# A change to a kernel

A Trainium2 kernel in Tile. Each change is traced through the code before it is run; then its result is given, and at the end why.

## The inputs

From the reference program:

~~~python
D_MODEL = 2048
BATCH = 1
SEQ = 256
DEPTH = 1
GDN_HEADS = 8
GDN_HEAD_DIM = 128
GDN_WIDTH = GDN_HEADS * GDN_HEAD_DIM
GDN_CONV = 4
GDN_CHUNK = 64
MOBA_HEADS = 8
MOBA_HEAD_DIM = 128
MOBA_WIDTH = MOBA_HEADS * MOBA_HEAD_DIM
MOBA_BLOCK = 256
MOBA_TOPK = 3
MOBA_QBLOCK = 64
ROPE_THETA = 500000.0
ROPE_DIM = MOBA_HEAD_DIM // 4
D_FF = 5632
FFN_CONV = 3
NORM_EPS = 1e-6
NEG_INF = -1e30
IN_SPLITS = (3 * GDN_WIDTH, GDN_HEADS, GDN_HEADS, GDN_WIDTH, 3 * MOBA_WIDTH, D_MODEL, D_MODEL)
IN_DIM = sum(IN_SPLITS)
kernel_name = "hybrid_gdn_moba_convffn"
_drawn_inputs = setup_inputs
def setup_inputs(seed: int = 0) -> dict:
    key = jax.random.key(seed)
    ks = jax.random.split(key, 20)
    f32 = jnp.float32
    L = DEPTH
    def nrm(k, shape, scale):
        return jax.random.normal(k, shape, f32) * scale
    x = nrm(ks[0], (BATCH, SEQ, D_MODEL), 1.0)
    positions = jnp.broadcast_to(jnp.arange(SEQ, dtype=jnp.int32), (BATCH, SEQ))
    ln1 = 1.0 + nrm(ks[1], (L, D_MODEL), 0.02)
    w_in = nrm(ks[2], (L, D_MODEL, IN_DIM), D_MODEL ** -0.5)
    gdn_conv = nrm(ks[3], (L, GDN_CONV, 3 * GDN_WIDTH), GDN_CONV ** -0.5)
    gdn_a_log = jnp.log(jax.random.uniform(ks[4], (L, GDN_HEADS), f32, 1.0, 16.0))
    dt = jnp.exp(jax.random.uniform(ks[5], (L, GDN_HEADS), f32, math.log(1e-3), math.log(1e-1)))
    gdn_dt_bias = dt + jnp.log(-jnp.expm1(-dt))
    gdn_norm = 1.0 + nrm(ks[6], (L, GDN_HEAD_DIM), 0.02)
    w_branch_a = nrm(ks[7], (L, GDN_WIDTH, D_MODEL), GDN_WIDTH ** -0.5)
    w_branch_b = nrm(ks[8], (L, MOBA_WIDTH, D_MODEL), MOBA_WIDTH ** -0.5)
    w_out = nrm(ks[9], (L, D_MODEL, D_MODEL), D_MODEL ** -0.5)
    ln2 = 1.0 + nrm(ks[10], (L, D_MODEL), 0.02)
    w_up = nrm(ks[11], (L, D_MODEL, 2 * D_FF), D_MODEL ** -0.5)
    ffn_conv = nrm(ks[12], (L, FFN_CONV, 2 * D_FF), FFN_CONV ** -0.5)
    ffn_conv_bias = nrm(ks[13], (L, 2 * D_FF), 0.01)
    w_down = nrm(ks[14], (L, D_FF, D_MODEL), D_FF ** -0.5)
    final_norm = 1.0 + nrm(ks[15], (D_MODEL,), 0.02)
    return {"x": x, "positions": positions, "ln1": ln1, "w_in": w_in, "gdn_conv": gdn_conv,
            "gdn_a_log": gdn_a_log, "gdn_dt_bias": gdn_dt_bias, "gdn_norm": gdn_norm,
            "w_branch_a": w_branch_a, "w_branch_b": w_branch_b, "w_out": w_out, "ln2": ln2,
            "w_up": w_up, "ffn_conv": ffn_conv, "ffn_conv_bias": ffn_conv_bias,
            "w_down": w_down, "final_norm": final_norm}
def setup_inputs(seed=0):
    import zlib
    import numpy as np
    out = dict(_drawn_inputs(seed))
    spreads = {}
    factors = {'ln1': 4.473, 'gdn_norm': 8.0, 'ln2': 13.867, 'ffn_conv_bias': 27.179, 'final_norm': 7.54}
    for name, (base, spread) in spreads.items():
        noise = np.random.default_rng([zlib.crc32(name.encode()), seed]).standard_normal(out[name].shape)
        drawn = base * np.exp(spread * noise) if base else spread * noise
        out[name] = jnp.asarray(drawn.astype(out[name].dtype))
    for name, factor in factors.items():
        out[name] = (out[name] * factor).astype(out[name].dtype)
    return out
~~~

## The kernel

This version passes the check below. Parts that the changes do not touch are left out, as marked.

~~~python
import math
from contextlib import ExitStack, nullcontext
from fractions import Fraction
import numpy as np
import concourse.bass as bass
import concourse.tile as tile
from concourse import mybir
from concourse._compat import with_exitstack
F32 = mybir.dt.float32
F32R = mybir.dt.float32r
I32 = mybir.dt.int32
AF = mybir.ActivationFunctionType
ALU = mybir.AluOpType
AX = mybir.AxisListType
PSUM = bass.MemoryType.PSUM
P = 128
T = 256
D = 2048
KD = D // P
H = 8
KB = H
DFF = 5632
# ... lines 23 to 28 stand in the diff
KICKS = {"gate": (7,), "up": (1, 23)}
ATT_SCALE = 128 ** -0.5
CONST_FIELDS = [
    ("ident", 128), ("nm", 128), ("mb", 4 * 32), ("nm3", 3 * 128), ("invf", 1), ("rows", 160),
]
def const_array():
    c = {}
    i = np.arange(P)
    c["ident"] = np.eye(P)
    c["nm"] = np.where(i[None, :] >= i[:, None], 0.0, -1e30)
    c["mb"] = np.kron(np.eye(4), np.ones((32, 32)))
# ... lines 40 to 49 left out
def pi_parts(scale, n):
    out = []
    two_pi = Fraction("6.283185307179586476925286766559005768394338798750211641949889")
    rest = two_pi * Fraction(scale)
    for i in range(n - 1):
        e = math.floor(math.log2(float(rest))) - 11
        q = Fraction(2) ** e
        part = (rest // q) * q
        out.append(float(part))
        rest -= part
    out.append(float(np.float32(float(rest))))
    return out
@with_exitstack
# ... lines 63 to 69 stand in the diff
    def r3(t, b):
        return t.rearrange("p (a b) -> p a b", b=b)
    def mmg(ps, pairs, start=True, stop=True, **kw):
# ... lines 73 to 83 stand in the diff
        while len(made) < min(due[0], 2 * len(stream)):
            n, h = divmod(len(made), 2)
            if n > 1 and (n - 2, h) not in gone:
                return
            t = stream[n]
            if h == 0 and "raw" not in t:
                t["raw"] = fetch(t["src"])
            with tc.issue_after(t["after"]) if "after" in t else nullcontext():
                made.append(load_half(t["raw"], h, **t["how"]))
    taken = [0]
    def take():
        n = taken[0]
        taken[0] += 1
# ... lines 97 to 100 left out
    def main_mm(ps, a, b, start, stop):
        mark[0] = pe.matmul(ps, a, b, start=start, stop=stop, skip_group_check=True).ins
        passed[0] += b.free_size()
        if passed[0] >= 6144:
            due[0] = 2 * taken[0] + 3
            pump()
        spent[0] += 215 if b.free_size() > T else 108
        if spent[0] >= EVERY:
            spent[0] = 0
            tick()
    def low(hi, lo, src, eng=None):
        return (eng or dve).tensor_tensor(lo, src, hi.bitcast(F32), op=ALU.subtract)
    def split(hi, lo, src):
        highs.append(act.copy(hi, src))
# ... lines 115 to 119 left out
    def halves(at, into=None):
        return into or [wpool.tile([P, HALF + 64], F32R, name=t, tag=t, bufs=4)[:, at:at + HALF] for t in ("wh", "wl")]
    def fetch(src):
        raw = wpool.tile([P, 2048], F32, name="wraw", tag="wraw", bufs=3)
        sp.dma_start(raw, src)
        return raw
    def load_w(src, into=(None, None), piece=HALF, raw=None, at=0):
        raw = raw or fetch(src)
        return [load_half(raw, h, piece, at, into[h]) for h in range(2)]
    def load_half(raw, h, piece=HALF, at=0, into=None):
        wh, wl = halves(at, into)
        for o in range(0, HALF, piece):
            lows.append(split(wh[:, o:o + piece], wl[:, o:o + piece], raw[:, h * HALF + o:h * HALF + o + piece]))
# ... lines 133 to 138 left out
    ones = keep.tile([P, P], F32, name="ones")
    pool.memset(ones, 1.0)
    epst = keep.tile([P, 1], F32, name="epst")
    act.activation(epst, ones[:, 0:1], AF.Identity, scale=EPS)
    pst = [None, None, None]
    class Parts:
        def __init__(self, pool, kt, name, turned=0, **kw):
            self.kt = kt
            self.flat = pool.tile([P, kt * 2 * T + turned * (64 + len(TURNED) * T)], F32R, name=name, **kw)
            self.all = self.flat[:, :kt * 2 * T].rearrange("p (k s t) -> p k s t", s=2, t=T)
# ... lines 149 to 155 left out
    def psum_pools(mm, sd):
# ... lines 157 to 159 left out
        pst[0] = pst[2].enter_context(tc.tile_pool(name="ps_mm", bufs=mm, space=PSUM, reuse_waits="tile"))
        pst[1] = pst[2].enter_context(tc.tile_pool(name="ps_sd", bufs=sd, space=PSUM, reuse_waits="tile"))
# ... lines 162 to 166 left out
    def block(ps, j, nw, x, kt, k0=0, k1=None, turn=False):
        n, w = nw
        for k in range(k0, k1 or kt):
            o = (k + (j * kt if kt == H else 0)) * P
            wh, wl = cut(w, o, P)
            for w_, a in ((wh, 0), (wh, 1), (wl, 0)):
                main_mm(ps[:, j], w_, x.one(k, a, turn), j == k == a == 0 and w_ is wh,
                        k == kt - 1 and w_ is wl)
            if (o + P) % HALF == 0:
                gone.add((n, o // HALF))
    def chunk(x, kt, name, steps=((0, 0, None), (1, 0, None)), c=None):
        ps = mmt("ps_" + name)
        ws = {}
        if kt == H:
            ws = dict.fromkeys(range(2), take())
        if c in KICKS.get(name, ()):
            ws[0] = take()
            idle = sdt("kick")
            for _ in range(3):
                pe.matmul(idle[:, :P], ws[0][1][0][0][:, :P], x.one(0, 0)[:, :P], start=True, stop=True)
        for j, k0, k1 in steps:
            if j not in ws:
                ws[j] = take()
            block(ps, j, ws[j], x, kt, k0, k1, bool(again) and name in ("gdn", "z", "moba"))
        return ps
    def join(dst, ps, r):
        with tc.high_priority():
            dve.tensor_tensor(dst, ps, r, op=ALU.mult)
    def scaled(xv, lnv, k, x, eng=None):
        for j in range(xv.shape[1]):
            if eng is dve:
                dve.tensor_scalar(x.one(k + j, 0), xv[:, j, :], lnv[:, k + j:k + j + 1], None, op0=ALU.mult)
            else:
                act.activation(x.one(k + j, 0), xv[:, j, :], AF.Identity, scale=lnv[:, k + j:k + j + 1])
            dve.scalar_tensor_tensor(x.one(k + j, 1), xv[:, j, :], lnv[:, k + j:k + j + 1],
                                     x.one(k + j, 0).bitcast(F32), op0=ALU.mult, op1=ALU.subtract)
    def rstd(parts, tp, name, r=None):
        ps = sdt(name)[:, :T]
        mmg(ps, [(ones, t) for t in parts])
        r = r or tp.tile([P, T], F32, name=name)
        act.activation(r, ps, AF.Sqrt, bias=epst, scale=1.0 / D)
        dve.reciprocal(r, r)
# ... lines 209 to 212 left out
    hp = hst.enter_context(tc.tile_pool(name="hp", bufs=1, side="right"))
    hc = Parts(hp, KD, "hc", 1, tag="hc")
    gts = [keep.tile([P, 2, T], F32, name=f"gt{c}") for c in range(2)]
    front = ExitStack()
    fk = front.enter_context(tc.tile_pool(name="fk", bufs=1))
    n1 = ExitStack()
    g = n1.enter_context(tc.tile_pool(name="n1", bufs=1, side="right"))
    first = g.tile([P, 16 + KD * 6 * P], F32, name="first")
    ln1f = first[:, :16]
    xw = first[:, 16:].rearrange("p (k n) -> p k n", k=KD)
    xs, ws = xw[:, :, :T], xw[:, :, T:]
    steps = [(k, k + 1) for k in range(6)] + [(k, k + 2) for k in range(6, KD, 2)]
    for a, e in steps:
# ... lines 226 to 228 left out
        sp.dma_start(first[:, o[0]:o[1]], w_first[:, o[0]:o[1]])
    sp.dma_start(vc, vec)
    warm = sdt("warm")
    for _ in range(10):
        pe.matmul(warm[:, :P], ones, ones, start=True, stop=True)
# ... lines 234 to 236 left out
    for a, e in steps:
# ... lines 238 to 240 left out
        scaled(xs[:, a:e], ln1f, a, hc, None if a else dve)
        lows.append(split(*wv, ws[:, a:e]))
        for t, x_ in ((0, 0), (0, 1), (1, 0)):
            for k in range(a, e):
                for b in range(4):
                    pe.matmul(ps_two[b // 2][:, b % 2], wv[t][:, k - a, b * P:(b + 1) * P], hc.one(k, x_),
                              start=(k == t == x_ == b % 2 == 0), stop=(k == KD - 1 and t == 1), skip_group_check=True)
        if e in (8, 12, 16):
            i = e // 4 - 2
            with tc.issue_after(highs[-1].ins):
                act.activation(sq[i], xs[:, 4 * i:4 * i + 4], AF.Square)
        if e == 14:
            with tc.issue_after(lows[-1].ins):
                dve.tensor_tensor(sq[0], sq[0], sq[1], op=ALU.add)
    with tc.issue_after(highs[-1].ins):
        act.activation(sq[3], xs[:, 12:], AF.Square)
    ps_q0, ps_k0 = ps_two
    wbd = g.tile([P, KD, 16], F32, name="wbd")
    sp.dma_start(wbd, w_bd)
    bd = fk.tile([16, 2], F32, name="bd")
    sp.dma_start(bd, bdv)
    cwv = fk.tile([P, 24, 4], F32, name="cwv")
    sp.dma_start(cwv, convw)
    csize = sum(n for _, n in CONST_FIELDS)
    ct = fk.tile([P, csize], F32, name="ct")
    sp.dma_start(ct, cst)
# ... lines 267 to 271 left out
    with tc.issue_after(lows[-1].ins):
        for t in (sq[2], sq[3]):
            dve.tensor_tensor(sq[0], sq[0], t, op=ALU.add)
        dve.tensor_tensor(sq[0][:, 0:2], sq[0][:, 0:2], sq[0][:, 2:4], op=ALU.add)
        summed = dve.tensor_tensor(sq[0][:, 0], sq[0][:, 0], sq[0][:, 1], op=ALU.add)
    with tc.issue_after(highs[-1].ins):
        for k in TURNED:
            act.copy(hc.one(k, 1, True), hc.one(k, 1).bitcast(F32))
    again.append(True)
    dve.tensor_tensor(wbd, wbd, ln1f[:, :, None].to_broadcast([P, KD, 16]), op=ALU.mult)
    s = sdt("ps_bd")[:, :T]
    for k in range(KD):
        o = k % 4 * 32
        pe.matmul(s[o:o + 16], wbd[:, k, :], xs[:, k], start=(k < 4), stop=(k >= KD - 4), skip_group_check=True)
    psr = sdt("R1")[:, :T]
    pe.matmul(psr, ones, sq[0][:, 0, :], start=True, stop=True)
    R1 = fk.tile([P, T], F32, name="R1")
    rooted = act.activation(R1, psr, AF.Sqrt, bias=epst, scale=1.0 / D)
    turned_over = dve.reciprocal(R1, R1)
    R1b = both(R1)
    def pair(w, i):
        return [w[2 * i], w[2 * i + 1]]
    def tiles(srcs, **how):
        for t in srcs:
            stream.append({"src": t, "how": how})
    def values(gr):
        tiles([w_mv[2 * gr + q] for q in range(4)], at=PLACE["v"])
    for gr in range(4):
        for a in range(0 if gr else 2, 4):
            tiles(pair(w_gdn, 4 * gr + a), at=24)
        if gr == 3:
            values(2)
        for a in range(2):
            tiles(pair(w_moba, 2 * gr + a), at=24)
        if gr == 0:
            values(0)
    stream[0]["after"] = summed.ins
    stream[1]["after"] = turned_over.ins
    for c in range(16):
        tiles(pair(w_gate, c), at=24)
    for c in range(8):
        tiles([w_ba[c], w_bb[c]], at=24)
    for c in range(8):
        tiles(pair(w_o, c), at=24, piece=HALF if c else 512)
    for c in range(NF):
        tiles([w_up[c], w_up[NF + c]], at=24)
    z0 = fk.tile([16, T], F32, name="z0")
# ... lines 319 to 326 stand in the diff
    cols = fk.tile([P, 7, 16], F32, name="cols")
    n1.close()
    ya = fk.tile([P, H, T], F32, name="ya")
    yb = fk.tile([P, H, T], F32, name="yb")
    gl_st = ExitStack()
    gl = gl_st.enter_context(tc.tile_pool(name="gl", bufs=2, reuse_waits="tile"))
    m_st = ExitStack()
    m = m_st.enter_context(tc.tile_pool(name="m", bufs=2, reuse_waits="tile"))
    gdn_st = ExitStack()
# ... lines 336 to 341 stand in the diff
        with late():
            dve.tensor_copy(ang, posi)
        dve.tensor_scalar(ang, ang, C["invf"], None, op0=ALU.mult)
        qn = m.tile([P, 32], F32, name="qn", tag="s_")
        MAGIC = 1.5 * 2 ** 23
        def turns(src, scale):
            with late():
                dve.tensor_scalar(qn, src, 1.0 / (2 * math.pi * scale), MAGIC, op0=ALU.mult, op1=ALU.add)
            dve.tensor_scalar(qn, qn, -MAGIC, None, op0=ALU.add)
        def less(dst, part):
            dve.scalar_tensor_tensor(dst, qn, -part, dst, op0=ALU.mult, op1=ALU.add)
# ... lines 353 to 356 left out
        turns(ang, 2.0 ** 22)
# ... lines 358 to 363 left out
        turns(ang, 2.0 ** 11)
# ... lines 365 to 368 left out
        for t in (ang, lo1):
            turns(t, 1.0)
# ... lines 371 to 374 left out
        dve.tensor_tensor(ang, ang, lo1, op=ALU.add)
        dve.tensor_tensor(ang, ang, lo2, op=ALU.add)
        turns(ang, 1.0)
# ... lines 378 to 380 left out
        dve.tensor_scalar(ang, ang, 3.1415925, -3.1415925, op0=ALU.min, op1=ALU.max)
        cs = m.tile([P, 2, 32], F32, name="cs_", tag="s_")
        act.activation(cs[:, 1], ang, AF.Sin)
        act.activation(cs[:, 0], ang, AF.Sin, scale=0.5)
        yield
        dve.tensor_tensor(cs[:, 0], cs[:, 0], cs[:, 0], op=ALU.mult)
        dve.tensor_scalar(cs[:, 0], cs[:, 0], -2.0, 1.0, op0=ALU.mult, op1=ALU.add)
        for a in range(2):
            for j in range(2):
                pool.dma_start(dram(dS, a * 32 * T + j * T, (2 * T, 16), (1, T)), cs[:, a])
# ... lines 391 to 426 stand in the diff
        pt_.append(pt)
        for i in range(2):
            pe.transpose(pt[:, i * 16:i * 16 + 16], gc[:, i * P:(i + 1) * P], ident[:16, :16])
            pe.transpose(pt[:, 48 + i * 16:64 + i * 16], beta[:, i * P:(i + 1) * P], ident[:16, :16])
        pe.transpose(pt[:, 32:48], rem, ident[:16, :16])
        for i in range(2):
            pe.transpose(pt[:, 80 + 16 * i:96 + 16 * i], R1[:16, i * P:(i + 1) * P], ident[:16, :16])
    def turned_out():
# ... lines 435 to 460 stand in the diff
            yield
            for j in range(2):
                w = cwv[:, b0 + j, :]
                for d in (1, 2, 3):
                    dve.scalar_tensor_tensor(t[:, j, d:], un[:, j, :T - d], w[:, 3 - d:4 - d], t[:, j, d:],
                                             op0=ALU.mult, op1=ALU.add)
                yield
            if to is None:
# ... lines 469 to 480 stand in the diff
    S2 = fk.tile([P, 2, P], F32, name="S2")
    UB = fk.tile([P, 2, 2, P], F32, name="UB")
    for t in (S1, S2, UB):
        pool.memset(t, 0.0)
    def dram(t, offset, *ap):
        return bass.AP(tensor=t.tensor, offset=t.offset + offset, ap=[list(x) for x in ap])
    def wait(n):
        for _ in range(n):
            yield
# ... lines 490 to 495 stand in the diff
        act.activation(sq, kq[:, 1], AF.Square)
        yield
        kqh = g.tile([P, 2, 2, T], F32R, name="kqh", bufs=1)
        kql = g.tile([P, 2, 2, T], F32R, name="kql", bufs=1)
        split(kqh, kql, kq)
        yield
        pq = sdt("ssq")[:, :P]
        for c, (i, j) in enumerate(((0, 0), (0, 1), (1, 0), (1, 1))):
            pe.matmul(pq[32 * c:32 * c + 32], ones[:, :32], sq[:, j, i * P:(i + 1) * P], start=True, stop=True,
                      skip_group_check=True)
# ... lines 506 to 508 left out
        for j in range(2):
            p0.append(r3(sdt("g0"), T))
# ... lines 511 to 514 left out
        if left:
            turned_in(left[0])
# ... lines 517 to 521 left out
        if left:
            turned_out()
            left.clear()
        dve.tensor_tensor(gam[:, :, 0::2, :], gam[:, :, 0:2, :], nm[:, None, None, :].to_broadcast([P, 2, 2, P]), op=ALU.add)
# ... lines 526 to 532 left out
        dve.tensor_scalar(st[:, 0, :], pq[:, ::32], EPS, P * EPS, op0=ALU.add, op1=ALU.mult)
        dve.tensor_scalar(st[:, 3, :], st[:, 1, :], EPS, None, op0=ALU.add)
        dve.reciprocal(st[:, 3, :], st[:, 3, :])
        dve.tensor_tensor(st[:, 3, :].rearrange("p (a b) -> p a b", b=2),
                          st[:, 3, :].rearrange("p (a b) -> p a b", b=2), cols[:, 3:5, h0:h0 + 2], op=ALU.mult)
        for j in range(2):
            c = 8 + h0 + j
            for q, a in enumerate((0, 2, 1)):
                act.activation(gam[:, j, q, :], gam[:, j, q, :], AF.Exp, bias=cols[:, a, c:c + 1])
        yield from wait(2)
# ... lines 543 to 549 left out
        for j in range(2):
            for b in range(2):
                o = slice(64 * b, 64 * b + 64)
                act.activation(rt2[64 * j:64 * j + 64, :, b], st[o, 1, j::2], AF.Sqrt, bias=epst[o])
# ... lines 554 to 571 left out
        yield from wait(2)
# ... lines 573 to 575 left out
        yield from wait(2)
        Xa = g.tile([P, 33 * 32], F32, name="Xa", bufs=1)
        pool.dma_start(Xa[:, :1024], dram(dC, 0, (1024, 16), (0, 8), (1, 1024)))
        yield from wait(4)
        pool.memset(r3(Xa, 33)[:, :, 0:1], -1.0)
        yield from wait(2)
        Xd = X.rearrange("p (e x) -> p e x", e=2)[:, :, :64].rearrange(
            "p e (r c) -> p e r c", c=32)
        Ad = Xa.rearrange("p (e x) -> p e x", e=2)[:, :, :512].rearrange("p e (m c) -> p e m c", c=32)
        for i in range(1, 16):
            tm = g.tile([P, 2, 2, 16], F32, name="tm", tag="tm", bufs=1)
            dve.tensor_tensor(tm[:, :, :, :i + 1], Xd[:, :, :, :i + 1],
                              Ad[:, :, None, :i + 1, i].to_broadcast([P, 2, 2, i + 1]), op=ALU.mult)
            dve.tensor_reduce(Xd[:, :, :, i], tm[:, :, :, :i + 1], axis=AX.X, op=ALU.add, negate=True)
            if i % 3 == 2:
                yield
        X0, Xm, X1 = Xd[:, 0, :, :16], r3(X[:, :64], 32)[:, :, 16:], Xd[:, 1, :, :16]
# ... lines 593 to 598 stand in the diff
        def rows(dst, w, a, neg):
            tm = g.tile([P, 2, 16, 16], F32, name="tw", tag="tm", bufs=1)
            dve.tensor_tensor(tm, w[:, :, None, :].to_broadcast([P, 2, 16, 16]),
                              a.rearrange("p m c -> p c m")[:, None].to_broadcast([P, 2, 16, 16]), op=ALU.mult)
            dve.tensor_reduce(dst, tm, axis=AX.X, op=ALU.add, negate=neg)
        W = g.tile([P, 2, 16], F32, name="W", bufs=1)
        rows(W, X0, r3(Xa[:, :512], 32)[:, :, 16:], True)
        yield
        Xr = g.tile([P, 16, 16], F32, name="Xr", bufs=1)
        pool.dma_start(Xr.rearrange("p m c -> p (m c)"), dram(dX, 0, (256, 16), (0, 8), (1, 256)))
        yield from wait(5)
        rows(Xm, W, Xr, False)
        yield
        dE = dr.tile([16, 32, 32], F32, name="dE")
# ... lines 613 to 618 stand in the diff
        for j in range(2):
            pool.dma_start(S2[64 * j:64 * j + 64, :, 64 * j:64 * j + 64],
                           dram(dA, j * (P + 1) * P + 64, (P, 64), (2 * (P + 1) * P, 2), (1, 64)))
        yield from wait(2)
        for b in range(2):
            for q in range(4):
                pool.dma_start(UB[32 * q:32 * q + 32, :, b, 32 * q:32 * q + 32],
                               dram(dE, q % 2 * 8192 + q // 2 * 2048 + b * 1024, (32, 32), (4096, 2), (1, 32)))
            yield
        yield from wait(2)
        Et = gl.tile([P, 2, 32], F32, name="Et", bufs=1)
        dve.transpose(Et, E[:, 0])
        yield from wait(2)
        py = r3(sdt("py")[:, :64], 32)
        for i in range(2):
            pe.matmul(py[:, i], S1[:, i], Et[:, i], start=True, stop=True)
        yield
        Y = gl.tile([P, 2, 4, 32], F32, name="Y", bufs=1)
        dve.tensor_tensor(Y, py[:, :, None, :].to_broadcast([P, 2, 4, 32]),
                          r3(C["mb"], 32)[:, None].to_broadcast([P, 2, 4, 32]), op=ALU.mult)
        yield from wait(2)
        pu = r3(sdt("pu")[:, :64], 32)
        for i in range(2):
            pe.matmul(pu[:, i], Y[:, i].rearrange("p a b -> p (a b)"), E[:, 1, i], start=True, stop=True)
        yield
        for j in range(2):
            for b in range(2):
                o = 64 * j + 32 * b
                act.mul(UB[64 * j:64 * j + 32, :, b, 64 * j + 32:64 * j + 64], pu[o:o + 32], -1.0)
        yield
        u = gl.tile([P, 4, P], F32, name="u", bufs=1)
# ... lines 650 to 652 left out
        for i in range(2):
# ... lines 654 to 660 left out
            pz = sdt("z0")[:, :P]
# ... lines 662 to 664 left out
            yield from wait(2)
            p1_ = sdt("w1")[:, :P]
            pe.matmul(p1_, UB[:, i, 1], vb[:, i, 1], start=True, stop=True)
            yield
            apart(i, 1, p1_)
            yield
            if i == 0:
                pr = r3(sdt("r1"), P)
                for j in range(2):
                    pe.matmul(pr[:, j, :], aq0[:, j, 0, P:], u[:, j, :], start=True, stop=True)
                yield
                for j in range(2):
                    for b in range(2):
                        o = slice(64 * j, 64 * j + 64)
                        dve.tensor_tensor(vb[o, 1, b], vb[o, 1, b], pr[64 * b:64 * b + 64, j, :], op=ALU.subtract)
                yield from wait(2)
        po = r3(sdt("po"), P)
        for j in range(2):
            pe.matmul(po[:, j, :], aq0[:, j, 1, :P], u[:, j, :], start=True, stop=True)
            mmg(po[:, 2 + j, :], [(aq0[:, j, 1, P:], u[:, j, :]), (aq1[:, j, 1, :], u[:, 2 + j, :])])
        yield
        ot = gl.tile([P, 4, P], F32, name="ot", bufs=1)
        for p in range(4):
            act.activation(ot[:, p], po[:, p], AF.Square, accum_out=st[:, 4, p:p + 1])
        yield
        dve.scalar_tensor_tensor(st[:, 5, :], st[:, 4, :], 1.0 / P, st[:, 0, :], op0=ALU.mult, op1=ALU.add)
        yield
        act.activation(st[:, 6, :], st[:, 5, :], AF.Sqrt)
        yield
        dve.reciprocal(st[:, 7, :], st[:, 6, :])
        yield
        for p in range(4):
            act.mul(ot[:, p], po[:, p], st[:, 7, p:p + 1])
        yield from wait(2)
        pot = r3(sdt("pot"), T)
        for i in range(2):
            for j in range(2):
                pe.transpose(pot[:, j, i * P:(i + 1) * P], ot[:, 2 * i + j, :], ident)
# ... lines 703 to 708 stand in the diff
        Xs = m.tile([P, 2, P], F32, name="Xs", bufs=1)
        def each(f):
# ... lines 711 to 716 stand in the diff
        for b in range(2):
            dve.tensor_tensor(Xs[:, b], X_[:, 1 - b], CS[:, 1], op=ALU.mult)
        dve.tensor_tensor(Xc[:, 0], Xc[:, 0], Xs[:, 0], op=ALU.subtract)
        dve.tensor_tensor(Xc[:, 1], Xc[:, 1], Xs[:, 1], op=ALU.add)
        each(lambda t, b, o: pool.dma_start(t, Xc[o, b]))
        yield from wait(4)
        ss, pss, mxs = [], [], []
        for j in range(2):
            ps = sdt("sc")
            pe.matmul(ps[:, :T], q[:, j, P:], k[:, j, :], start=True, stop=True)
            pe.matmul(ps[:, T:T + P], q[:, j, :P], k[:, j, :P], start=True, stop=True)
            pss.append(ps)
        yield
        def largest(j):
            s_ = m.tile([P, 3 * P], F32, name="s_")
            mx = m.tile([P, 4], F32, name="mx")
            dve.tensor_tensor(s_, pss[j][:, :3 * P], C["nm3"], op=ALU.add)
# ... lines 734 to 736 left out
            ss.append(s_)
            mxs.append(mx)
        def exps(j):
            s_, mx = ss[j], mxs[j]
            act.activation(s_[:, :T], s_[:, :T], AF.Exp, bias=mx[:, 0:1], scale=ATT_SCALE, accum_out=mx[:, 2:3])
            act.activation(s_[:, T:], s_[:, T:], AF.Exp, bias=mx[:, 1:2], scale=ATT_SCALE, accum_out=mx[:, 3:4])
        def share(j):
            s_, mx = ss[j], mxs[j]
            dve.reciprocal(mx[:, 2:4], mx[:, 2:4])
# ... lines 746 to 753 left out
        yield from wait(2)
# ... lines 755 to 757 left out
        yield from wait(2)
        pps = []
        for j in range(2):
# ... lines 761 to 765 left out
            pps.append(pp)
        yield
        for j in range(2):
            pT = m.tile([P, 3 * P], F32, name="pT_")
            act.copy(pT, pps[j][:, :3 * P])
            ss[j] = pT
        yield from wait(2)
        py = r3(sdt("py_b"), T)
        for j in range(2):
            pT = ss[j]
            pe.matmul(py[:, j, :], v[:, 0, j * P:(j + 1) * P], pT[:, :T], start=True, stop=False,
                      skip_group_check=True)
            pe.matmul(py[:, j, P:], v[:, 1, j * P:(j + 1) * P], pT[:, T:], start=False, stop=True,
# ... lines 779 to 810 stand in the diff
        if gr == 0:
            bg.append(rotary())
        if gr == 3:
            sp.dma_start(ffv, ffw)
# ... lines 815 to 820 stand in the diff
            qk.append(t)
        return qk
    def values_of():
        ps = [mmt("ps_v").rearrange("p a b -> p (a b)") for _ in range(2)]
        for q_ in range(4):
            n, w = take()
            for h in range(2):
                for i in range(2):
                    s = slice(i * P, (i + 1) * P)
                    for k in range(2 * h, 2 * h + 2):
                        a = q_ * 4 + k
                        wh, wl = cut(w, k * 512, 512)
                        main_mm(ps[i], hc.one(a, 0)[:, s], wh, a == 0, False)
                        main_mm(ps[i], hc.one(a, 0)[:, s], wl, False, False)
                        main_mm(ps[i], hc.one(a, 1)[:, s], wh, False, a == KD - 1)
                gone.add((n, h))
# ... lines 837 to 840 left out
    def attend(gr, qk, v4):
        bg.append(moba(2 * gr, *qk, v4[:, :, (gr % 2) * T:(gr % 2 + 1) * T]))
# ... lines 843 to 846 left out
    delta(1)
    attend(1, queries(1), v4)
    delta(2)
    qk = queries(2)
    delta(3)
    v4 = values_of()
    attend(2, qk, v4)
    attend(3, queries(3), v4)
    def gate(c, t):
        join(t, chunk(hc, KD, "gate", c=c), R1b)
# ... lines 857 to 864 stand in the diff
    more = gp.tile([P, 14, 2, T], F32, name="gts")
# ... lines 866 to 873 stand in the diff
    yp = y_st.enter_context(tc.tile_pool(name="yp", bufs=1, side="right", reuse_waits="tile"))
    yc = []
    for t, nm_ in ((ya, "a"), (yb, "b")):
        yc.append(Parts(yp, H, "yc" + nm_))
        for i in range(4):
            s = slice(2 * i, 2 * i + 2)
            act.copy(yc[-1].two(2 * i, 0), t[:, s])
            low(yc[-1].two(2 * i, 0), yc[-1].two(2 * i, 1), t[:, s], pool)
    front.close()
    m_st = ExitStack()
    m = m_st.enter_context(tc.tile_pool(name="mp", bufs=1, reuse_waits="tile"))
    m.tile([P, 8], F32, name="before_mc")
    mc = Parts(m, KD, "mc")
    for c in range(8):
        bts = [yp.tile([P, 2, T], F32, name="bt", bufs=3) for _ in range(2)]
        join(bts[0], chunk(yc[0], H, "br"), gts[c])
        ps = chunk(yc[1], H, "br")
        if c < 7:
            join(bts[1], ps, gts[8 + c])
            pool.tensor_tensor(gts[c], bts[0], bts[1], op=ALU.add)
            split(mc.two(2 * c, 0), mc.two(2 * c, 1), gts[c])
            continue
        for j in range(2):
            join(bts[1][:, j], ps[:, j], gts[8 + c][:, j])
            with tc.high_priority():
                dve.tensor_tensor(gts[c][:, j], bts[0][:, j], bts[1][:, j], op=ALU.add)
# ... lines 900 to 902 left out
    bkeep = bk.enter_context(tc.tile_pool(name="bkeep", bufs=1, side="right", reuse_waits="tile"))
    bp = ExitStack()
    b = bp.enter_context(tc.tile_pool(name="b", bufs=2, reuse_waits="tile"))
    xst = ExitStack()
    xp = xst.enter_context(tc.tile_pool(name="xp", bufs=1, side="right", reuse_waits="tile"))
    xt = xp.tile([P, 8, KD, 32], F32, name="xt")
    R2 = bkeep.tile([P, T], F32, name="R2")
    sqa = b.tile([P, 2, T], F32, name="sqa", bufs=1)
    h2 = Parts(hp, KD, "h2", 1, tag="hc")
    for c in range(8):
        steps = ((0, 0, KD - 2), (1, 0, 8), (0, KD - 2, KD), (1, 8, KD))
        ps = chunk(mc, KD, "wo", c=c, **({} if c else dict(steps=steps)))
        if c % 2 == 0:
            xb = b.tile([P, 4, T], F32, name="xb")
            sp.dma_start(xb, xT[:, 2 * c:2 * c + 4, :])
        xc = xb[:, c % 2 * 2:c % 2 * 2 + 2]
        dve.tensor_tensor(xc, xc, ps, op=ALU.add)
# ... lines 920 to 922 left out
        else:
            sq = b.tile([P, 2, T], F32, name="sq2")
            act.activation(sq, xc, AF.Square)
            (pool if c < 7 else dve).tensor_tensor(sqa, sqa, sq, op=ALU.add)
        if c < 7:
            dve.transpose(xt.rearrange("p a k d -> p k a d")[:, 2 * c:2 * c + 2], xc.rearrange("p k (a t) -> p k a t", t=32))
    dve.tensor_tensor(sqa[:, 0], sqa[:, 0], sqa[:, 1], op=ALU.add)
# ... lines 930 to 934 left out
    b = bk.enter_context(tc.tile_pool(name="b2", bufs=2, reuse_waits="tile"))
    xn = b.tile([P, 2, 4, KD, 32], F32, name="xn", bufs=1)
# ... lines 937 to 941 left out
    ak = bk.enter_context(tc.tile_pool(name="ak", bufs=1, side="right", reuse_waits="tile"))
    acts = ak.tile([P, NF, T], F32, name="acts")
    for c in range(NF):
        ps = chunk(h2, KD, "up", c=c)
        un = b.tile([P, 2, T], F32, name="unf")
        join(un, ps, R2b)
        t = b.tile([P, 2, T], F32, name="cvf")
        for j in range(2):
            w = ffv[:, j * NF + c, :]
            act.activation(t[:, j, :], un[:, j, :], AF.Identity, scale=w[:, 2:3], bias=w[:, 3:4])
            for d in (1, 2):
                dve.scalar_tensor_tensor(t[:, j, d:], un[:, j, :T - d], w[:, 2 - d:3 - d], t[:, j, d:],
                                         op0=ALU.mult, op1=ALU.add)
        sg = b.tile([P, T], F32, name="sg")
        act.activation(sg, t[:, 0, :], AF.Silu)
# ... lines 957 to 960 left out
    ps_d = ctx.enter_context(tc.tile_pool(name="ps_d", bufs=1, space=PSUM, reuse_waits="tile"))
    pd = [[ps_d.tile([P, 512], F32, name=f"pd{i}_{n}") for n in range(4)] for i in range(2)]
    order = [(1, 2), (1, 3)] + [(0, n) for n in range(4)] + [(1, 0), (1, 1)]
    def residual(i, n):
        t = pd[i][n].rearrange("p (k r d) -> p k r d", r=4, d=32)
        dve.tensor_tensor(t, t, xn[:, i, :, 4 * n:4 * n + 4].rearrange("p r k d -> p k r d"), op=ALU.add)
    LAST = 4
    wl = {}
    tail = Parts(hp, KD, "tail", 1, tag="hc").flat[:, :8192].rearrange("p (t k n) -> p t k n", t=2, k=2)
# ... lines 970 to 989 left out
    for i in range(2):
# ... lines 991 to 993 left out
        for q, (n, o, w_) in enumerate(pieces):
            for k in range(NF - LAST, NF):
                down(i, n, k, k == NF - 1, o, w_)
            if o == 0:
                scr = b.tile([P, 512], F32, name="scr")
                ots.append(b.tile([P, 512], F32, name="ot_", bufs=5))
# ... lines 1000 to 1002 left out
            if q == len(pieces) - 2:
                dve.tensor_reduce(sm[:, 5:6], sm[:, :q + 1], axis=AX.X, op=ALU.add)
                dve.tensor_scalar(sm[:, 5:6], sm[:, 5:6], 1.0 / D, EPS, op0=ALU.mult, op1=ALU.add)
        act.activation(sm[:, 7:8], sm[:, q:q + 1], AF.Sqrt, bias=sm[:, 5:6], scale=1.0 / D)
        dve.reciprocal(sm[:, 6:7], sm[:, 7:8])
        for n in (1, 3, 2, 0):
# ... lines 1009 to 1011 left out
            elif n == 0:
# ... lines 1013 to 1015 left out
            (act if n in (1, 2) else sp).dma_start(out[i * P:(i + 1) * P, c], ots[n])
# ... lines 1017 to 1022 left out
def kernel(x, positions, ln1, w_in, gdn_conv, gdn_a_log, gdn_dt_bias, gdn_norm, w_branch_a, w_branch_b,
           w_out, ln2, w_up, ffn_conv, ffn_conv_bias, w_down, final_norm):
    import concourse.bacc as bacc
    from concourse.bass_utils import run_bass_kernel_spmd
# ... lines 1027 to 1041 left out
    xT = x[0].T.reshape(KD, P, T).transpose(1, 0, 2)
    ln1c = cols(np.asarray(ln1)[0])
    w_gdn = by_group(*(blocks(w_in[:, i * W:(i + 1) * W]) for i in range(3)), z_)
    first = np.concatenate([xT] + [w.reshape(P, KD, P) for w in w_gdn[:4]], axis=2).reshape(P, -1)
    arrays = {
# ... lines 1047 to 1056 left out
        "w_bd": w_in[:, 3 * W:3 * W + 16].reshape(KD, P, 16).transpose(1, 0, 2),
# ... lines 1058 to 1068 left out
    ins, args = {}, []
    for name, a in arrays.items():
        a = np.ascontiguousarray(a)
        ins[f"in_{name}"] = a
        args.append(nc.dram_tensor(f"in_{name}", a.shape, mybir.dt.from_np(a.dtype), kind="ExternalInput").ap())
    args.append(nc.dram_tensor("out_0", (T, D), F32, kind="ExternalOutput").ap())
    with tile.TileContext(nc, schedule_with_timeline_sim=True) as tc:
        layer_kernel(tc, *args)
    r = run_bass_kernel_spmd(nc, [ins], core_ids=[0])
    return np.asarray(r.results[0]["out_0"]).reshape(1, T, D)
~~~

## The check

Each version is built for the chip and then run in the instruction-level simulator with its race detector on. The run must end, and the outputs must be finite and agree with the reference within bounds. A version can fail by a data race, a semaphore race, a deadlock, NaN or inf, wrong values, a read of memory that it has not written, or a refusal by the build. The simulator fills memory that was never written with NaN and refuses most reads of bytes that still belong to an earlier tile. Tile gives a tile its slot at its first write; tiles of one tag take their slots in the order in which the code first writes them, while other ready work may be reordered; a deadlock over slots is found when the kernel is built.

## Change 1, to the kernel above

~~~diff
--- before.py
+++ after.py
@@ -23,6 +23,9 @@
 NF = DFF // P
 EPS = 1e-6
 EVERY = 1700
+ROOM = 1300
+TABLE = 1220
+TABLES = (AF.Exp, AF.Sigmoid, AF.Silu, AF.Sqrt, AF.Sin)
 PLACE = {"v": 8}
 TURN = 48
 TURNED = (11,)
@@ -63,7 +66,25 @@
 def layer_kernel(ctx: ExitStack, tc: tile.TileContext, w_first, xT, pos, cst, vec, convw, ffw, bdv,
                  w_gdn, w_bd, w_moba, w_mv, w_gate, w_ba, w_bb, w_o, w_up, w_dn, fnorm, out):
     nc = tc.nc
-    pe, act, dve, pool, sp = nc.tensor, nc.scalar, nc.vector, nc.gpsimd, nc.sync
+    pe, pool, sp = nc.tensor, nc.gpsimd, nc.sync
+    class Metered:
+        def __init__(self, eng, name, per, each):
+            self.eng, self.name, self.per, self.each, self.table = eng, name, per, each, None
+        def __getattr__(self, op):
+            f = getattr(self.eng, op)
+            def run(*args, **kw):
+                n = max([a.free_size() for a in (*args, *kw.values()) if hasattr(a, "free_size")], default=0)
+                if op == "reciprocal":
+                    n *= 6
+                if op == "dma_start":
+                    n = 0
+                func = [a for a in (*args, *kw.values()) if isinstance(a, type(AF.Exp)) and a in TABLES]
+                extra = TABLE if func and func[0] != self.table else 0
+                self.table = func[0] if func else self.table
+                met(self.name, n * self.per + self.each, extra)
+                return f(*args, **kw)
+            return run
+    act, dve = Metered(nc.scalar, "act", 0.87, 110), Metered(nc.vector, "dve", 1.03, 60)
     keep = ctx.enter_context(tc.tile_pool(name="keep", bufs=1))
     wst = ExitStack()
     wpool = wst.enter_context(tc.tile_pool(name="wpool", bufs=2))
@@ -73,11 +94,22 @@
         n = len(pairs)
         for i, (a, b) in enumerate(pairs):
             pe.matmul(ps, a, b, start=(start and i == 0), stop=(stop and i == n - 1), **kw)
-    bg = []
+    quick, bg, load = [], [], {"dve": 0.0, "act": 0.0}
+    def met(name, n, more=0.0):
+        load[name] += n + more
+    def step(jobs, it):
+        if next(it, bg) is bg:
+            jobs.remove(it)
     def tick():
-        for it in list(bg):
-            if next(it, bg) is bg:
-                bg.remove(it)
+        for e in load:
+            load[e] = max(load[e] - EVERY, 0.0)
+        for jobs, most in ((quick, 2 * ROOM), (bg, ROOM)):
+            for it in list(jobs):
+                if max(load.values()) < most:
+                    step(jobs, it)
+    def flushed(jobs):
+        while jobs:
+            step(jobs, jobs[0])
     spent, mark = [0], [None]
     stream, made, gone, due, passed = [], [], set(), [0], [0]
     def pump():
@@ -319,8 +351,6 @@
     beta = z0
     with tc.issue_after(rooted.ins):
         act.copy(z0, s[:16, :])
-    for o in (32, 64, 96):
-        dve.tensor_tensor(z0, z0, s[o:o + 16, :], op=ALU.add)
     ea = fk.tile([16, 1], F32, name="ea")
     gc = fk.tile([16, T], F32, name="gc")
     CS = fk.tile([P, 2, P], F32, name="CS")
@@ -336,6 +366,8 @@
     dr = gdn_st.enter_context(tc.tile_pool(name="dr", bufs=2, space=bass.MemoryType.DRAM))
     g = gdn_st.enter_context(tc.tile_pool(name="g", bufs=2, side="right", reuse_waits="tile"))
     def rotary():
+        while not left:
+            yield
         posi = m.tile([P, 32], I32, name="posi", tag="pT_")
         sp.dma_start(posi, pos)
         ang = m.tile([P, 32], F32, name="ang", tag="s_")
@@ -391,36 +423,48 @@
         yield from wait(2)
         for a in range(2):
             pool.dma_start(CS[:, a], dram(dS, a * 32 * T, (0, 2), (P, 64), (1, P)))
+        turned.append(True)
     def decay():
         nz, ez, den, sv, s2, pv, spv, gt = (m.tile([16, T], F32, name=n, tag=t) for n, t in (
             ("nz", "qk0"), ("ez", "qk0"), ("den", "qk1"), ("sv", "qk1"), ("s2", "s_"), ("pv", "s_"),
             ("spv", "pT_"), ("gt", "pT_")))
+        for o in (32, 64, 96):
+            dve.tensor_tensor(z0, z0, s[o:o + 16, :], op=ALU.add)
+        yield
         dve.tensor_tensor(z0, z0, R1[:16, :], op=ALU.mult)
         zb = gc
         dve.tensor_scalar(zb, z0, bd[:, 0:1], None, op0=ALU.add)
         dve.scalar_tensor_tensor(nz, zb, -1.0, zb, op0=ALU.mult, op1=ALU.min)
-        i = act.activation(ez, nz, AF.Exp)
-        with tc.issue_after(i.ins):
-            act.activation(beta, z0, AF.Sigmoid)
+        yield
+        act.activation(ez, nz, AF.Exp)
         act.activation(ea, bd[:, 1:2], AF.Exp)
+        yield
+        act.activation(beta, z0, AF.Sigmoid)
+        yield
         dve.tensor_scalar(den, ez, 2.0, None, op0=ALU.add)
         dve.reciprocal(den, den)
+        yield
         dve.tensor_tensor(sv, ez, den, op=ALU.mult)
         dve.tensor_tensor(s2, sv, sv, op=ALU.mult)
         dve.tensor_scalar(pv, s2, 1.0 / 15, None, op0=ALU.mult)
         for n in (13, 11, 9, 7, 5, 3):
+            if n in (13, 7):
+                yield
             dve.scalar_tensor_tensor(pv, pv, 1.0 / n, s2, op0=ALU.add, op1=ALU.mult)
+        yield
         dve.scalar_tensor_tensor(pv, pv, 1.0, sv, op0=ALU.add, op1=ALU.mult)
         dve.tensor_scalar(spv, zb, 0.0, None, op0=ALU.max)
         dve.scalar_tensor_tensor(spv, pv, 2.0, spv, op0=ALU.mult, op1=ALU.add)
+        yield
         dve.tensor_scalar(gt, spv, ea, -1.0, op0=ALU.mult, op1=ALU.mult)
         for i in range(2):
-            i_ = dve.tensor_tensor_scan(gc[:, i * P:(i + 1) * P], ones[:16, :], gt[:, i * P:(i + 1) * P], 0.0,
-                                        op0=ALU.mult, op1=ALU.add)
+            dve.tensor_tensor_scan(gc[:, i * P:(i + 1) * P], ones[:16, :], gt[:, i * P:(i + 1) * P], 0.0,
+                                   op0=ALU.mult, op1=ALU.add)
+        yield
         pool.dma_start(dG, gc)
         rem = m.tile([16, P], F32, name="rem", tag="qk0")
         dve.tensor_scalar(rem, gc[:, :P], gc[:, P - 1:P], -1.0, op0=ALU.subtract, op1=ALU.mult)
-        return i_.ins, rem
+        left.append(rem)
     pt_ = []
     def turned_in(rem):
         pt = sdt("pt_cols")
@@ -435,26 +479,19 @@
         pt = pt_.pop()
         dve.tensor_copy(cols.rearrange("p a b -> p (a b)"), pt[:, :112])
         dve.tensor_scalar(cols[:, 0:2, :].rearrange("p a b -> p (a b)"), pt[:, :32], -1.0, None, op0=ALU.mult)
-    left, early = [], []
+    left, early, ended, joined, turned = [], [], [], [], []
     order_st = ExitStack()
-    def conv4(t, ps, b0, to=None, mid=None):
-        un = g.tile([P, 2, T], F32, name="un", bufs=1)
-        join(un, ps, R1b)
-        with tc.issue_after(mid()) if mid else nullcontext():
-            for j in range(2):
-                w = cwv[:, b0 + j, :]
-                act.activation(t[:, j, :], un[:, j, :], AF.Identity, scale=w[:, 3:4])
-                for d in (1, 2, 3):
-                    dve.scalar_tensor_tensor(t[:, j, d:], un[:, j, :T - d], w[:, 3 - d:4 - d], t[:, j, d:],
-                                             op0=ALU.mult, op1=ALU.add)
-        if to is None:
-            act.activation(t, t, AF.Silu)
-        else:
-            act.activation(to, t.rearrange("p j (b c) -> p j b c", c=64), AF.Silu)
-    def conv_turns(t, ps, b0, to=None):
-        un = g.tile([P, 2, T], F32, name="un", bufs=1)
-        join(un, ps, R1b)
+    def conv_turns(t, ps, b0, to=None, now=True):
+        def begin():
+            un = g.tile([P, 2, T], F32, name="un", bufs=1)
+            join(un, ps, R1b)
+            return un
+        if now:
+            flushed(quick)
+            un_ = begin()
         def turns():
+            un = un_ if now else begin()
+            joined.append(ps)
             yield
             for j in range(2):
                 act.activation(t[:, j, :], un[:, j, :], AF.Identity, scale=cwv[:, b0 + j, 3:4])
@@ -469,12 +506,12 @@
                 act.activation(t, t, AF.Silu)
             else:
                 act.activation(to, t.rearrange("p j (b c) -> p j b c", c=64), AF.Silu)
-        bg.append(turns())
+        return turns()
     def soon(f):
         def turns():
             yield
             f()
-        bg.append(turns())
+        quick.append(turns())
     dG = dr.tile([16, T], F32, name="dG", bufs=1)
     dS = dr.tile([2, 32, T], F32, name="dS", bufs=1)
     S1 = fk.tile([P, 2, P], F32, name="S1")
@@ -490,6 +527,8 @@
     def late():
         return tc.issue_after(lows[-1].ins)
     def gdn(h0, kq, v):
+        while h0 == 0 and (not left or convs[0]):
+            yield
         gam = g.tile([P, 2, 3, P], F32, name="gam", bufs=1)
         pool.dma_start(gam[:, :, 0:2, :].rearrange("p j a b -> p j (a b)"), dram(dG, (8 + h0) * T, (0, P), (T, 2), (1, T)))
         sq = g.tile([P, 2, T], F32, name="sqq", bufs=1)
@@ -593,6 +632,8 @@
         dX = dr.tile([16, 256], F32, name="dX")
         pool.dma_start(dX.rearrange("q (a r c) -> (q a) r c", r=2, c=16), X1)
         yield
+        while 2 * len(ended) < h0:
+            yield
         for q in range(4):
             pool.dma_start(S1[32 * q:32 * q + 32, :, 32 * q:32 * q + 32],
                            dram(dA, q * 64 * (P + 1) + 32, (P, 32), (2 * (P + 1) * P, 2), (1, 32)))
@@ -613,6 +654,7 @@
         for e in range(2):
             pool.dma_start(dram(dE, 512 * e, (1024, 16), (64, 8), (1, 64)), X[:, 64 * e:64 * e + 64])
         early.append(h0)
+        print("job", h0, "early at", taken[0])
         yield from wait(2)
         E = gl.tile([P, 2, 2, 32], F32, name="E", bufs=1)
         pool.dma_start(E.rearrange("p e i c -> p (e i) c"), dram(dE, 0, (32, P), (4096, 4), (1, 32)))
@@ -703,6 +745,8 @@
         yield
         yv = ya[:, h0:h0 + 2, :]
         dve.scalar_tensor_tensor(yv, pot, gnv, yv, op0=ALU.mult, op1=ALU.mult)
+        ended.append(h0)
+        print("job", h0, "ended at", taken[0])
     def moba(h0, q, k, v):
         X_ = m.tile([P, 2, P], F32, name="X_", bufs=1)
         Xc = m.tile([P, 2, P], F32, name="Xc", bufs=1)
@@ -711,6 +755,8 @@
             for a, t in enumerate((q, k)):
                 for b in range(2):
                     f(t[16 * b:16 * b + 16].rearrange("p j t -> p (j t)"), b, slice(64 * a, 64 * a + 64))
+        while not turned:
+            yield
         each(lambda t, b, o: pool.dma_start(X_[o, b], t))
         yield from wait(4)
         dve.tensor_tensor(Xc, X_, CS[:, 0:1, :].to_broadcast([P, 2, P]), op=ALU.mult)
@@ -779,32 +825,38 @@
                       skip_group_check=True)
         yield
         act.copy(yb[:, h0:h0 + 2, :], py)
+    convs = [True]
+    def need(n):
+        while len(joined) < n:
+            print("forced", n, taken[0])
+            step(quick, quick[0])
     def delta(gr):
         h0 = 2 * gr
         kq = g.tile([P, 2, 2, T], F32, name="kq", bufs=1)
         v = g.tile([P, 4, 2 * 64], F32, name="v", bufs=1)
         vt = g.tile([P, 2, T], F32, name="vt", bufs=1)
-        for a, t in enumerate((kq[:, 1], kq[:, 0], vt)):
-            if gr == 0 and a < 2:
-                ps = (ps_q0, ps_k0)[a]
-            else:
-                if gr == 0:
-                    order_st.enter_context(tc.manual_schedule(engines={
-                        mybir.EngineType.DVE, mybir.EngineType.Activation, mybir.EngineType.Pool}))
-                ps = chunk(hc, KD, "gdn")
-            if gr == 0 and a == 1:
-                def mid():
-                    i, rem = decay()
-                    left.append(rem)
-                    return i
-                conv4(t, ps, 8 * a + h0, mid=mid)
-            elif gr == a == 0:
-                conv4(t, ps, 8 * a + h0)
-            elif a < 2:
-                conv_turns(t, ps, 8 * a + h0)
-            else:
-                conv_turns(t, ps, 8 * a + h0, v.rearrange("p b (j c) -> p j b c", c=64))
+        vd = v.rearrange("p b (j c) -> p j b c", c=64)
+        if gr == 0:
+            order_st.enter_context(tc.manual_schedule(engines={
+                mybir.EngineType.DVE, mybir.EngineType.Activation, mybir.EngineType.Pool}))
+            bg.append(decay())
+            def first_convs():
+                yield from conv_turns(kq[:, 1], ps_q0, h0, now=False)
+                yield from conv_turns(kq[:, 0], ps_k0, 8 + h0, now=False)
+                while not pv_:
+                    yield
+                yield from conv_turns(vt, pv_[0], 16 + h0, vd, now=False)
+                convs.clear()
+                convs.append(False)
+            pv_ = []
+            quick.append(first_convs())
+            pv_.append(chunk(hc, KD, "gdn"))
+        else:
+            for a, t in enumerate((kq[:, 1], kq[:, 0], vt)):
+                quick.append(conv_turns(t, chunk(hc, KD, "gdn"), 8 * a + h0, vd if a == 2 else None))
         yv = ya[:, h0:h0 + 2, :]
+        if gr == 0:
+            need(1)
         join(yv, chunk(hc, KD, "z"), R1b)
         soon(lambda: act.activation(yv, yv, AF.Silu))
         bg.append(gdn(h0, kq, v))
@@ -815,6 +867,8 @@
     def queries(gr):
         qk = []
         for a in range(2):
+            if gr == 0:
+                need(2 + a)
             ps = chunk(hc, KD, "moba")
             t = m.tile([P, 2, T], F32, name=f"qk{a}")
             join(t, ps, R1b)
@@ -857,8 +911,11 @@
         soon(lambda: act.activation(t, t, AF.Sigmoid))
     for c in range(2):
         gate(c, gts[c])
+    n = 0
     while len(early) < 4:
         tick()
+        n += 1
+    print("flush early", n)
     gdn_st.close()
     y_st = ExitStack()
     gp = y_st.enter_context(tc.tile_pool(name="gp", bufs=1, side="right", reuse_waits="tile"))
@@ -866,8 +923,11 @@
     gts += [more[:, c] for c in range(14)]
     for c in range(2, 16):
         gate(c, gts[c])
-    while bg:
+    n = 0
+    while quick or bg:
         tick()
+        n += 1
+    print("flush", n)
     order_st.close()
     m_st.close()
     gl_st.close()
~~~

### Trace

**1. Hunks in order.**
- Constants `ROOM`, `TABLE`, `TABLES`: build-time numbers.
- `Metered` wraps `act` and `dve` and adds a cost to `load` before each call.
- `quick`, `bg`, `step`, `tick`, `flushed`: in `tick`, jobs advance only under a load limit.
- The three adds into `z0` from PSUM `s` (tag of `sdt`) leave the prologue.
- `rotary` waits on `left`; it appends `turned` at its end.
- `decay` becomes a generator holding those adds; tags `qk0`, `qk1`, `s_`, `pT_` of pool `m` (bufs=2).
- `conv4` is removed; `conv_turns` gains `now` and returns its generator; tag `un` (bufs=1).
- `soon` goes to `quick`.
- `gdn` waits on `left`, `convs`, `ended`; `moba` waits on `turned`.
- `need`, new `delta`: `manual_schedule` on DVE, ACT and Pool opens before the first convolutions; `ps_q0`, `ps_k0`, `pv_[0]` are read later.
- `need(2 + a)` in `queries(0)`; the flush loops count and cover `quick`.

**2. `Metered`.** `run` returns `f(*args, **kw)`, so `.ins` survives. `isinstance` is tested before `a in TABLES`, so no access pattern is compared. `met` and `load` are defined before the first `act.activation(epst, ...)`. `eng is dve` in `scaled` compares the same wrapper object. Each emitted instruction is unchanged.

**3. Does tracing end?** `EVERY` is 1700 and `main_mm` adds 108 for 256 columns, so a tick falls every 16 matmuls; a chunk of 2 × 16 × 3 = 96 matmuls gives 6 ticks. Each tick lowers `load` by 1700, and a waiting job adds nothing, so the limits 2600 and 1300 reopen. `flushed(quick)` steps `jobs[0]` only; its members are finite, and the one wait, `while not pv_`, is met right after the first chunk. In `need`, `quick[0]` is `first_convs` until it ends, and it appends to `joined` three times, matching need(1), need(2), need(3).

**4. First convolutions.** With `now=False`, `begin()` runs inside `turns`, and the three `yield from` calls run in sequence, so each `un` is written after the previous readers were traced. With `now=True`, `flushed(quick)` precedes `begin()`. The argument `chunk(...)` is evaluated first and may tick `quick`, which is harmless. The single slot of `un` is always released by earlier instructions.

**5. `mmt` slots.** Live tiles at `delta(0)`: `ps_q0`, `ps_k0`, then `pv_[0]`. need(1) traces the join of q before the z chunk takes a fourth tile, need(2) the join of k before the fifth, need(3) the join of v before the sixth. This fits three slots: each later tile finds a slot whose reader is traced ahead of it. The value of `mm` is left out.

**6. Moved adds.** `act.copy(z0, s[:16, :])` still comes first; each add takes one PSUM input, `s[o:o + 16, :]` for o = 32, 64, 96, all written by the loop `o = k % 4 * 32`. Question: does holding `s` longer block `sdt`? `decay` is first in `bg`, and its first step holds the adds. The only printed `sdt` user during the first chunks is `kick`, whose keys are "gate" and "up". `gdn(0)` waits for `left`, which follows the adds. No user of `sdt` after the prologue is traced ahead of them.

**7. `kq` and `v` for `gdn(0)`.** `convs[0]` turns False after the third convolution; clear and append have no yield between them. Both inputs are written first.

**8. `kq` and `v` for `gdn(2)`, `gdn(4)`, `gdn(6)`.** There is no explicit wait. In `delta(1)` the k convolution call flushes q, and the v call flushes k, so `kq` is complete before `bg.append(gdn(...))`. The v convolution has five steps: to the first yield, the Identity pair, j = 0, j = 1, Silu. The z chunk gives 6 ticks; a step of three 256-column ops costs 3 × (264 + 60) = 972, under 1700. `quick` is served first with limit 2600, and `bg` steps only when load is under 1300, so on any tick where `gdn` advances every `quick` job ahead has had a chance at a lower load. The lines that read `v` are left out, but `gdn` has many yields before the solve.

**9. Slot reuse of `kq` (bufs=1) in `delta(1)`.** The new tile's first write is on ACT in manual order; the old tile's readers are `act.activation(sq, kq[:, 1], ...)` and `split(kqh, kql, kq)`, the first two steps of `gdn(0)`. Question: are they traced before that write? Between lie the chunks z, two of "moba", `values_of` and the first "gdn" chunk of group 1, over 30 ticks. `decay` needs about 11 steps and `first_convs` about 13. The margin is wide but depends on throttling. `v` is read later in `gdn(0)`, by lines left out, so its release before the Silu of group 1 cannot be settled here.

**10. Shared tags between `decay` and `queries(0)`.** First writes on `qk0`: `nz`, `ez`, `rem`, and t0 of `queries(0)`. On `qk1`: `den`, `sv`, t1. Question: can t0 come too early? `ez` is released by `dve.tensor_tensor(sv, ez, den, ...)` in step 6 of `decay`; `rem` comes in step 11. The join of t0 follows three chunks, about 18 ticks. If `rem` is written first, t0 takes the slot of `ez`, already free. If t0 comes first, it takes the slot of `nz` and `rem` takes that of `ez`; both are free by step 6. But the initial load from the prologue and the `quick` steps delay the `decay` steps. t1 needs `den` released, also step 6, with 24 ticks available. The second t0 needs `rem` read by `turned_in` early in `gdn(0)`, long before `queries(1)`.

**11. `rotary`.** `while not left` holds it until `decay` has traced all uses of `s_` and `pT_`, so `posi`, `ang`, `qn` follow released tiles. Question: can `left.clear()` in `gdn(0)` come before `rotary` looks? `gdn(0)` sits before `rotary` in `bg`, but the clear lies at least three steps after the start of `gdn(0)`. A miss needs `rotary` skipped on each of those ticks, through load passing 1300 just after the `gdn` step. `left` is probably filled while `gdn(0)` still waits on `convs` at no cost, and then `rotary` passes on that tick or the next. A miss would leave `while quick or bg` spinning at build time.

**12. `moba` and `ended`.** `turned` is appended after the DMAs into `CS`, so the read of `CS[:, 0:1, :]` follows its writer. `while 2 * len(ended) < h0`: h0 = 0 passes at once, h0 = 2 needs one ended job, h0 = 6 needs three. `S1`, `S2`, `UB` are rewritten only after the former job's matmuls are traced. `dG` is written in the last step of `decay`, together with `left.append(rem)`, ahead of the `gam` DMA.

**13. `yv` and gates.** The Silu of `soon` takes two ticks in `quick`; the final multiply on `yv` lies dozens of steps later. Pending `quick` jobs at `gdn_st.close()` touch `gts`, outside pool `g`. The last flush drains both lists before `order_st.close()`.

**14. Forecast.** No printed line gives a fault on every schedule. Ranked possibilities: a slot deadlock at build from throttled readers under manual order (steps 5, 9, 10), then a missed `left` (step 11), then an early read of `v` (step 8). The riskiest new access is the deferred read of `ps_q0`, `ps_k0` and `pv_[0]`, closed by `need(1)` and `need(2 + a)`. The version is expected to pass.

Verdict before the run: it passes the check (chance of passing: 66 in 100).

### Result

The version deadlocked.

~~~text
DeadlockException: Deadlock detected!
Tile ez_1105 (needed by I-1153, InstActivation from kernel.py::85) is waiting for a slot of tag 'qk0' of pool 'm' (bufs=2); all of that tag's slots are held by nz_1104, qk0_832.
Tile wraw_1364 (needed by I-1365, InstDMACopy from kernel.py::156) is waiting for a slot of tag 'wraw' (without tag= or offset=, a tile's tag is its name) of pool 'wpool' (bufs=3); all of that tag's slots are held by wraw_1164, wraw_1225, wraw_1295.
If the tiles on a line above must be live at the same time, raise bufs= for their tag or give some of them another tag.
  line 1135, in kernel: with tile.TileContext(nc, schedule_with_timeline_sim=True) as tc:
~~~

## Trying a fix

`ez_1105` needs a `qk0` slot while `nz_1104` and `qk0_832` hold both. The numbers show that `queries(0)` made its tile before `decay` made `nz`. The Exp into `ez` itself reads `nz`, and the readers of `qk0_832` lie in `moba(0)`, traced later; manual ACT order closes the cycle. `wraw_1364` is likely a follower: its slots await splits behind that Exp. The change let `tick` skip `decay`: undrained prologue load, weight splits and `quick` exceed `ROOM`, whereas `need` only forces convolutions. `decay` must be traced before t0. A lasting flag supplies this, and `rotary` needs it too, since `left.clear()` can precede its look. The same lag threatens the one-slot `kq`, `v` and `rem`, so each later `delta` waits for the former `early`.

~~~diff
--- before.py
+++ after.py
@@ -367,5 +367,5 @@
     g = gdn_st.enter_context(tc.tile_pool(name="g", bufs=2, side="right", reuse_waits="tile"))
     def rotary():
-        while not left:
+        while not decayed:
             yield
         posi = m.tile([P, 32], I32, name="posi", tag="pT_")
@@ -466,4 +466,5 @@
         dve.tensor_scalar(rem, gc[:, :P], gc[:, P - 1:P], -1.0, op0=ALU.subtract, op1=ALU.mult)
         left.append(rem)
+        decayed.append(True)
     pt_ = []
     def turned_in(rem):
@@ -480,5 +481,5 @@
         dve.tensor_copy(cols.rearrange("p a b -> p (a b)"), pt[:, :112])
         dve.tensor_scalar(cols[:, 0:2, :].rearrange("p a b -> p (a b)"), pt[:, :32], -1.0, None, op0=ALU.mult)
-    left, early, ended, joined, turned = [], [], [], [], []
+    left, early, ended, joined, turned, decayed = [], [], [], [], [], []
     order_st = ExitStack()
     def conv_turns(t, ps, b0, to=None, now=True):
@@ -853,4 +854,6 @@
             pv_.append(chunk(hc, KD, "gdn"))
         else:
+            while len(early) < gr:
+                tick()
             for a, t in enumerate((kq[:, 1], kq[:, 0], vt)):
                 quick.append(conv_turns(t, chunk(hc, KD, "gdn"), 8 * a + h0, vd if a == 2 else None))
@@ -870,4 +873,6 @@
             if gr == 0:
                 need(2 + a)
+                while not decayed:
+                    tick()
             ps = chunk(hc, KD, "moba")
             t = m.tile([P, 2, T], F32, name=f"qk{a}")
~~~

All three `decay` tiles on `qk0` are now traced before t0, so t0 takes a slot with traced readers. The added loops end, because each `tick` drains 1700 from both loads, the `quick` jobs are finite, and within `bg` older jobs are served first. Before each later `delta`, the former job has passed `early`, which frees `kq`, `v` and `rem`. The remaining risk is the changed interleaving of `gdn` and `moba` over `sdt` slots and over the one-slot tiles of `gl`, whose counts and some readers are left out. Chance of passing: 70 in 100.

The patched version passed the check.

The run bears out that tracing `decay` before t0 removes the reported deadlock; the patched version was not run on a chip. The reported cycle does not need the `early` waits: they come after t0 of `queries(0)` and guard `kq` and `v`, which the message does not name, and whose last readers are partly in left-out lines. No hunk ran alone, so the run does not show whether those waits are needed. "one-slot `kq`, `v` and `rem`" is wrong for `rem`: tag `qk0` has two slots. In `queries(2)`, the reuse of t0's slot still has no explicit guard.

## Why change 1 failed

The rule comes from the message: tiles of one tag that must live together cannot outnumber `bufs`. The Exp of `decay` needs both slots of its tag, and the readers of t0 in `moba(0)` are traced only after `turned`, thus after `decay`. In the original kernel `mid()` traced `decay` whole inside the k convolution, before `queries(0)` wrote its first tile.

On a chip. The build stops while the instructions are being ordered, so no program exists and nothing reaches a chip.

The trace in hindsight. Step 10 looked at the right tag and closed it wrongly: "If t0 comes first, it takes the slot of `nz` and `rem` takes that of `ez`; both are free by step 6." It ordered t0 only against `rem` and assumed that `decay` had passed its Exp within 18 ticks. It noted that "the initial load from the prologue" delays the steps, but never summed it. On ACT alone the printed `Metered` costs of `scaled` (4991), the copies in `split` (8337), the four Squares (4004) and the Sqrt with its table (1553) give 18,885 before the first tick, against a limit of 1300. That sum alone would pass under the limit at the eleventh of the 18 ticks (18,885 − 11 × 1700 = 185). The weight splits of each chunk and the `quick` jobs, which are served first, add to both loads; part of that code is left out, so the printed costs do not fix the exact tick. The message settles the order: `nz` and `ez` are made in the first step of `decay`, and their numbers, 1104 and 1105, come after 832, so `decay` had not taken its first step when t0 was made. The same step's "24 ticks available" for t1 makes the same assumption on tag `qk1`.

Step 9's "The margin is wide" rests on the same unsummed load. Step 3's 6 ticks per chunk hold. Step 14 listed a slot deadlock first but called it only possible, and its forecast of a pass was wrong.

Of the other two suspicions, a missed `left` did not occur in the failing run, since tracing ended and the build reached the slot check; the patched version removes that case with `decayed`. An early read of `v` was not what failed, and the pass of the patched version does not show whether the failing version would have met it.

To carry over. When straight-line code becomes a generator stepped under a load limit and shares a pool tag with the main stream, add up the load at its start and what the main stream and the jobs served first add on the way, to find the tick of its first step. Then test the order in which the main stream's tile is written first: count the tiles live at once against `bufs`, and see whether that tile's readers wait on the generator.
